# A change to a kernel

A Trainium2 kernel in raw Bass. Each change is traced through the code before it is run; then its result is given, and at the end why.

## The inputs

From the reference program:

~~~python
D_MODEL = 1024
BATCH = 1
SEQ = 256
DEPTH = 2
N_A_LAYERS = DEPTH // 2
N_B_LAYERS = DEPTH - N_A_LAYERS
EPS = 1e-6
N_ADA = 6
MLSTM_HEADS = 4
MLSTM_QK_DIM = D_MODEL // (2 * MLSTM_HEADS)
MLSTM_V_DIM = D_MODEL // MLSTM_HEADS
MLSTM_CHUNK = 64
GATE_SOFTCAP = 15.0
MLSTM_QK_W = MLSTM_HEADS * MLSTM_QK_DIM
MLSTM_V_W = MLSTM_HEADS * MLSTM_V_DIM
MLSTM_PROJ = 2 * MLSTM_QK_W + MLSTM_V_W + D_MODEL + 2 * MLSTM_HEADS
FOX_HEADS = 8
FOX_HEAD_DIM = D_MODEL // FOX_HEADS
Q_BLOCK = 128
PEER_HEADS = 8
PEER_KEYS = 128
PEER_EXPERTS = PEER_KEYS * PEER_KEYS
PEER_QUERY_DIM = 256
PEER_HALF = PEER_QUERY_DIM // 2
PEER_TOPK = 16
PEER_TOKEN_CHUNK = 128
kernel_name = "yoco_mlstm_fox_peer_adaln"
F32 = jnp.float32
_drawn_inputs = setup_inputs
def setup_inputs(seed: int = 0) -> dict:
    key = jax.random.key(seed)
    ks = jax.random.split(key, 26)
    D = D_MODEL
    s = D ** -0.5
    def nrm(k, shape, scale):
        return jax.random.normal(k, shape, F32) * scale
    def gain(k, shape):
        return 1.0 + 0.02 * jax.random.normal(k, shape, F32)
    return {
        "x": nrm(ks[0], (BATCH, SEQ, D), 1.0),
        "c": nrm(ks[1], (BATCH, D), 1.0),
        "ada_w": nrm(ks[2], (DEPTH, D, N_ADA * D), s),
        "ada_b": nrm(ks[3], (DEPTH, N_ADA * D), 0.02),
        "mix_norm": gain(ks[4], (DEPTH, D)),
        "ffn_norm": gain(ks[5], (DEPTH, D)),
        "a_w_in": nrm(ks[6], (N_A_LAYERS, D, MLSTM_PROJ), s),
        "a_b_i": nrm(ks[7], (N_A_LAYERS, MLSTM_HEADS), 0.1),
        "a_b_f": 3.0 + 3.0 * jax.random.uniform(ks[8], (N_A_LAYERS, MLSTM_HEADS), F32),
        "a_h_norm": gain(ks[9], (N_A_LAYERS, D)),
        "a_w_out": nrm(ks[10], (N_A_LAYERS, D, D), s),
        "kv_ada_w": nrm(ks[11], (D, 2 * D), s),
        "kv_ada_b": nrm(ks[12], (2 * D,), 0.02),
        "kv_norm": gain(ks[13], (D,)),
        "kv_w": nrm(ks[14], (D, 2 * D + FOX_HEADS), s),
        "kv_b_f": 2.0 + 0.5 * jax.random.normal(ks[15], (FOX_HEADS,), F32),
        "kv_k_norm": gain(ks[16], (FOX_HEAD_DIM,)),
        "b_w_qo": nrm(ks[17], (N_B_LAYERS, D, 2 * D), s),
        "b_q_norm": gain(ks[18], (N_B_LAYERS, FOX_HEAD_DIM)),
        "b_w_out": nrm(ks[19], (N_B_LAYERS, D, D), s),
        "peer_wq": nrm(ks[20], (DEPTH, D, PEER_HEADS * PEER_QUERY_DIM), s),
        "peer_subkeys": nrm(ks[21], (DEPTH, 2, PEER_KEYS, PEER_HALF), PEER_HALF ** -0.5),
        "peer_u": nrm(ks[22], (DEPTH, PEER_EXPERTS, D), s),
        "peer_v": nrm(ks[23], (DEPTH, PEER_EXPERTS, D), PEER_HEADS ** -0.5),
    }
def setup_inputs(seed=0):
    import zlib
    import numpy as np
    out = dict(_drawn_inputs(seed))
    spreads = {}
    factors = {'a_b_i': 8.0,
     'a_h_norm': 3.208,
     'kv_ada_b': 4.393,
     'kv_norm': 6.573,
     'kv_k_norm': 7.718,
     'b_q_norm': 8.0}
    for name, (base, spread) in spreads.items():
        noise = np.random.default_rng([zlib.crc32(name.encode()), seed]).standard_normal(out[name].shape)
        drawn = base * np.exp(spread * noise) if base else spread * noise
        out[name] = __import__('jax').numpy.asarray(drawn.astype(out[name].dtype))
    for name, factor in factors.items():
        out[name] = (out[name] * factor).astype(out[name].dtype)
    return out
~~~

## The kernel

This version passes the check below. Parts that the changes do not touch are left out, as marked.

~~~python
from contextlib import ExitStack
import concourse.bass as bass
from concourse import mybir
F32 = mybir.dt.float32
F32R = mybir.dt.float32r
U32 = mybir.dt.uint32
ALU = mybir.AluOpType
ACT = mybir.ActivationFunctionType
AX = mybir.AxisListType
P = 128
D = 1024
DC = D // P
T = 256
G = T // P
# ... lines 15 to 29 left out
SEL = PR_H * PR_K
WCOLS = 512
# ... lines 32 to 57 left out
        self.pair = [ctx.enter_context(nc.psum_tensor(f"pair{k}", [P, 1024], F32)) for k in range(4)]
        self.bank = [self.pair[k // 2][:, (k % 2) * 512:(k % 2 + 1) * 512] for k in range(8)]
class Phase:
# ... lines 61 to 68 left out
    def sb(self, name, shape, dt=F32):
        return self.ctx.enter_context(self.nc.sbuf_tensor(f"{self.tag}_{name}", shape, dt))
    def sem(self, name):
        self.sems.append(self.nc.alloc_semaphore(f"{self.tag}_{name}"))
# ... lines 73 to 80 left out
class Project:
    def __init__(self, ph, slots, blocks, order):
        self.slots, self.blocks = slots, blocks
        self.loaded = [ph.sem(f"w_loaded{k}") for k in range(len(slots))]
        self.done = ph.sem("projected")
        self.rank = {unit: n for n, unit in enumerate(order)}
        self.last = {}
        for n, (name, _) in enumerate(order):
            self.last[name] = n + 1
        self.turn, self.before, users = {}, {}, {}
        for name, (_, _, _, slot) in blocks.items():
# ... lines 92 to 94 left out
    def through(self, name, n=0):
        return self.rank[name, n] + 1
    def load(self, eng, name):
        w, col, kind, slot = self.blocks[name]
        if self.before[name] is not None:
            eng.wait_ge(self.done, self.last[self.before[name]])
        rows = "(p c) n -> p c n" if kind == VECTOR else "(c p) n -> p c n"
        eng.dma_start(self.slots[slot], w.rearrange(rows, p=P)[:, :, col:col + WCOLS]
                      ).then_inc(self.loaded[slot], 16)
# ... lines 104 to 113 left out
    def whole(self, eng, name, g, out, xT):
        self.part(eng, name, g, out, xT, 0)
        self.part(eng, name, g, out, xT, 1)
# ... lines 117 to 129 left out
class AdaSum:
    def __init__(self, ph, chip, mats, slots, slot_of):
        self.chip, self.mats, self.slots, self.slot_of = chip, mats, slots, slot_of
        self.loaded = [ph.sem(f"ada_loaded{n}") for n in range(len(slots))]
        self.added = ph.sem("ada_added")
        self.turn = [slot_of[:n].count(slot) for n, slot in enumerate(slot_of)]
        self.before = [max([m for m in range(n) if slot_of[m] == slot], default=None) for n, slot in enumerate(slot_of)]
    def load(self, eng, first, count):
        for n in range(first, first + count):
            m, k = divmod(n, DC)
            w, col, _ = self.mats[m]
            if self.before[n] is not None:
                eng.wait_ge(self.added, self.before[n] + 1)
            eng.dma_start(self.slots[self.slot_of[n]], w.rearrange("(p k) n -> p k n", k=DC)[:, k, col:col + D]
                          ).then_inc(self.loaded[self.slot_of[n]], 16)
    def add(self, eng, first, count):
        for n in range(first, first + count):
            m, k = divmod(n, DC)
            acc, factor, src = self.mats[m][2], self.chip.cs[:, k:k + 1], self.slots[self.slot_of[n]]
            eng.wait_ge(self.loaded[self.slot_of[n]], 16 * (self.turn[n] + 1))
            if k == 0:
                eng.tensor_scalar(acc, src, factor, None, ALU.mult).then_inc(self.added, 1)
            else:
                eng.wait_ge(self.added, n)
                eng.scalar_tensor_tensor(out=acc, in0=src, scalar=factor, in1=acc, op0=ALU.mult, op1=ALU.add
                                         ).then_inc(self.added, 1)
class Behind:
# ... lines 157 to 159 left out
    def upto(self, at):
        while self.at is not None and self.at <= at:
# ... lines 162 to 165 left out
        self.chip, self.diag, self.banks = chip, diag, banks
        self.diag_done, self.spread, self.done = (ph.sem(n) for n in ("gate_diag_done", "gate_spread", "gate_row_done"))
    def dve(self, eng, gate):
        for c in range(DC):
            eng.tensor_scalar(self.diag[:, c * P:(c + 1) * P], self.chip.ident[:, :],
                              self.chip.mod[:, gate + c:gate + c + 1], None, ALU.mult).then_inc(self.diag_done, 1)
    def pe(self, eng, i):
        eng.wait_ge(self.diag_done, DC * (i + 1))
        for half in range(2):
            mm = eng.matmul(self.banks[half][:, :], self.chip.ones[:, :], self.diag[:, half * 512:(half + 1) * 512],
                            start=True, stop=True)
        mm.then_inc(self.spread, 1)
    def act(self, eng, i, row, pair):
        eng.wait_ge(self.spread, i + 1)
        eng.activation(row[:, :], pair[:, :], ACT.Copy).then_inc(self.done, 1)
# ... lines 181 to 187 stand in the diff
    GROUPS = LAYERS * G
    N = GROUPS * SEL
    PAIRS = PR_H // 2
    PER = 2 * PR_K
    BLOCKS = GROUPS * PAIRS
    EDGES = list(range(0, PER, 2 * BATCH)) + list(range(PER, N + 1, BATCH))
    NEAR_AT = 48
    ACT_SHIFT, DVE_SHIFT, POOL_SHIFT = 8, 14, 14 + U_SLOTS
    u_rows = a["peer_u"].rearrange("l e d -> (l e) d")
    v_rows = a["peer_v"].rearrange("l e d -> (l e) d")
    wi, wk, wq = a["a_w_in"][0], a["kv_w"], a["b_w_qo"][0]
    qk_cols, v_cols = ML_H * ML_DK, ML_H * ML_DV
    GATES = 2 * qk_cols + v_cols + D
    with ExitStack() as ctx:
        ph = Phase(nc, ctx, "net")
        bank, pair, x = chip.bank, chip.pair, chip.x
        acc = (pair[0], pair[1])
        work = ph.sb("work", [P, 6 * D])
        A, B, C, Dw, E, F = (work[:, n * D:(n + 1) * D] for n in range(6))
# ... lines 207 to 214 left out
        cols = ph.sb("cols", [P, 4 * N])
# ... lines 216 to 224 left out
        blocks = {"k": (wi, qk_cols, FEATURES, 0), "q": (wi, 0, FEATURES, 1),
                  "v0": (wi, 2 * qk_cols, GROUP, 2), "v1": (wi, 2 * qk_cols + WCOLS, GROUP, 3),
                  "o0": (wi, o_cols, GROUP, 4), "o1": (wi, o_cols + WCOLS, GROUP, 0),
                  "out0": (wo, 0, GROUP, 1), "out1": (wo, WCOLS, GROUP, 2),
                  "wq0": (a["peer_wq"][0], 0, GROUP, 4), "o0b": (wi, o_cols, GROUP, 1),
                  "wq1": (a["peer_wq"][0], WCOLS, GROUP, 3), "out0b": (wo, 0, GROUP, 1)}
        wide = ["wq2", "wq3"] + [f"vec{n}" for n in range(8)]
        for n in range(2, 4):
            blocks[f"wq{n}"] = (a["peer_wq"][0], n * WCOLS, GROUP, 4 - n % 2)
        for n in range(8):
            blocks[f"vec{n}"] = (a["ada_w"][1], G1 * D + n * WCOLS, VECTOR, 4 - n % 2)
        CHAIN = ("K0", "K1", "Q0", "Q1", "V0", "V1", "O0", "O1", "OUT0", "OUT1", "WQ0", "WQ1", "WQ2", "WQ3")
        source = [(wk, 0), (wk, 1), (wq, 0), (wq, 1), (wk, 2), (wk, 3), (wq, 2), (wq, 3), (a["b_w_out"][0], 0),
                  (a["b_w_out"][0], 1)] + [(a["peer_wq"][1], n) for n in range(4)]
        for g in range(G):
            for n, name in enumerate(CHAIN):
# ... lines 241 to 247 stand in the diff
        VECTORS = 8
        so = [v_all[:, (8 + g) * D:(9 + g) * D] for g in range(G)]
        ada_slots = [src[:, n * D:(n + 1) * D] for src in (u_all, v_all) for n in range(8)] + so
        ada = AdaSum(ph, chip, [(a["ada_w"][0], 0, sc0[:, 0:D]), (a["ada_w"][0], D, sc0[:, D:2 * D]),
                                (a["ada_w"][0], 2 * D, cols[:, 0:D]), (a["ada_w"][0], 3 * D, cols[:, D:2 * D]),
                                (a["ada_w"][0], 4 * D, sc0[:, 0:D]), (a["ada_w"][0], 5 * D, sc0[:, D:2 * D]),
                                (a["ada_w"][1], D, row_ffn[:, :]), (a["ada_w"][1], 0, B[:, :]),
                                (a["kv_ada_w"], 0, flat[:, 0:D]), (a["kv_ada_w"], D, flat[:, D:2 * D])],
                     ada_slots, [n if n < 16 else (4, 5, 6, 7, 16, 17)[(n - 16) % 6] if n < 48 else (6, 7, 4, 5)[n % 4]
                                 for n in range(80)])
        ADA = 80
        mq = flat[:, 0:D].rearrange("p (h t) -> p h t", h=ML_H)
        mk = flat[:, D:2 * D].rearrange("p (h t) -> p h t", h=ML_H)
        mv = v[:, :, :].rearrange("p g (h d) -> p g h d", h=ML_H)
        pw = [spare[:, 0:512], diags[:, 0:512], diags[:, 512:1024]]
        ti, tf, soft, Bs = (E[0:ML_H, n * T:(n + 1) * T] for n in range(4))
        ai, M, em = (F[0:ML_H, n * T:(n + 1) * T] for n in range(3))
# ... lines 265 to 268 left out
        dot, act, w = (cols[:, n * N:(n + 1) * N] for n in range(3))
        idx = cols[:, 3 * N:4 * N].rearrange("p (i k) -> p i k", i=BLOCKS).bitcast(U32)
        row = flat[0:1, 0:2 * WCOLS]
# ... lines 272 to 291 left out
        gate = ph.sb("gate", [P, BLOCKS, 2, PR_K])
# ... lines 293 to 296 left out
        Fr = ph.sb("F", [FX_H, T])
# ... lines 298 to 316 left out
        ml_evac, ml_rows, ml_scores, arg_done, pw_done, sd_done, row_ps, num_ps, num_sq, hmean, hroot, y_ready = (
            ph.sem(n) for n in ("ml_evacuated", "ml_rows", "ml_scores", "arg_done", "pw_done", "sd_done", "g1_row_ps",
                                "num_ps", "num_squared", "ml_mean", "ml_root", "ml_y"))
        so_done0, ml_turned, ml_yT = ph.sem("ml_so"), ph.sem("ml_y_turned"), ph.sem("ml_yT")
# ... lines 321 to 347 left out
        RANK = {(0, g, j): r for r, (g, j) in enumerate(FIRST)}
        RANK.update({(1, g, j): 8 + 4 * g + j for g in range(G) for j in range(4)})
        QUERY_AT = {2: 12, 3: 14, 4: 17, 5: 22, 6: 27, 7: 32}
# ... lines 351 to 357 left out
        before = [0, BATCHES[0]]
# ... lines 359 to 368 left out
        def xn_of(layer, g):
            return F if (layer, g) == (0, 1) else C
        @block.sync
        def _(eng):
            eng.dma_start(chip.cs[:, :], a["c"].rearrange("o (p k) -> (o p) k", k=DC)).then_inc(c_in, 16)
            eng.dma_start(wg[:, :, :], wi.rearrange("(c p) n -> p c n", p=P)[:, :, GATES:GATES + 2 * ML_H]
                          ).then_inc(wg_in, 16)
            eng.dma_start(bi[:, :], a["a_b_i"].rearrange("o h -> h o")).then_inc(bias_in, 16)
            eng.dma_start(bfg[:, :], a["a_b_f"].rearrange("o h -> h o")).then_inc(bias_in, 16)
            eng.dma_start(bf[:, :], a["kv_b_f"].rearrange("(h o) -> h o", o=1)).then_inc(f_in, 16)
            eng.wait_ge(ada.added, 10)
            pj.load(eng, "k")
            eng.wait_ge(ada.added, 12)
            pj.load(eng, "q")
            eng.wait_ge(ada.added, 16)
            for name in ("v0", "v1", "o0", "o1", "out0", "out1", "wq0"):
# ... lines 385 to 390 stand in the diff
                for name in CHAIN:
                    pj.load(eng, f"{name}/{g}")
            for g in range(G):
                eng.wait_ge(x_ffn, G + g + 1)
                eng.dma_start(out[g * P:(g + 1) * P, :], x[:, g, :]).then_inc(stored, 16)
            eng.wait_ge(stored, 16 * G)
        @block.gpsimd
        def _(eng):
            ada.load(eng, 0, 2)
            eng.memset(chip.ident[:, :], 0.0).then_inc(pool_step, 1)
            eng.memset(chip.minus_half[:, :], -0.5).then_inc(const_done, 1)
            eng.memset(chip.ones[:, :], 1.0).then_inc(const_done, 1)
            eng.memset(tri[:, :], 0.0).then_inc(pool_step, 1)
            eng.memset(mask[:, :], 0.0).then_inc(pool_step, 1)
# ... lines 405 to 407 left out
            ada.load(eng, 2, 14)
            eng.iota(chip.iota[:, :], [[1, P]], base=0, channel_multiplier=0,
                     allow_small_or_imprecise_dtypes=True).then_inc(const_done, 1)
            eng.affine_select(out=tri[:, :], in_=tri[:, :], compare_op=ALU.is_ge, fill=NEG, base=0,
                              pattern=[[1, P]], channel_multiplier=-1).then_inc(const_done, 1)
            eng.affine_select(out=mask[:, P:T], in_=mask[:, P:T], compare_op=ALU.is_ge, fill=-NEG, base=0,
                              pattern=[[-1, P]], channel_multiplier=1).then_inc(const_done, 1)
            def norm_root(i):
                eng.wait_ge(mean_done, i + 1)
                rsqrt(eng, chip, ss[:, i:i + 1], [P, 1]).then_inc(root_done, 1)
            def mlstm_root(g):
                eng.wait_ge(hmean, g + 1)
                rsqrt(eng, chip, rr[:, g, :], [P, ML_H]).then_inc(hroot, 1)
            eng.wait_ge(const_done, 1)
            norm_root(0)
            norm_root(1)
            ada.load(eng, 16, 37)
# ... lines 425 to 435 stand in the diff
                    yield s + slower(4)
                    norm_root(NORM[1, g, 1])
                    yield s + slower(14)
                    eng.wait_ge(hmean_done, 2 * g + 1)
                    rsqrt(eng, chip, hss[:, :], [P, FX_H]).then_inc(hroot_done, 1)
                    yield s + slower(18)
                    eng.wait_ge(hmean_done, 2 * g + 2)
                    rsqrt(eng, chip, hss[:, :], [P, FX_H]).then_inc(hroot_done, 1)
                    yield s + slower(END[g]) + slower(9)
                    norm_root(NORM[1, g, 2])
            def gather(rows, n, slot, landed):
                i, k = divmod(n, PER)
                eng.indirect_dma_start(slot, None, rows,
# ... lines 449 to 473 stand in the diff
                for c in range(DC):
                    mm = eng.transpose(dst[:, c * P:(c + 1) * P], src[:, c * P:(c + 1) * P], chip.ident[:, :])
                return mm
            def column_sums(src, first, count, to):
                for j in range(count):
                    mm = eng.matmul(to[:, j:j + 1], src[:, (first + j) * P:(first + j + 1) * P], chip.ones[:, 0:1],
                                    start=True, stop=True)
                mm.then_inc(ada_ps, 1)
            eng.wait_ge(ident_done, 1)
            eng.wait_ge(const_done, 2)
            eng.wait_ge(rows_in, 16 * 8)
            eng.transpose(AUX[:, 128:128 + MODS], vecb, chip.ident[0:MODS, 0:MODS])
            eng.transpose(AUX[:, 256:256 + GAINS], vecg, chip.ident[0:GAINS, 0:GAINS]).then_inc(vec_turned, 1)
            eng.wait_ge(sk_in, 16)
# ... lines 488 to 493 left out
            eng.wait_ge(ada.added, DC)
            eng.wait_ge(vec_read, 2)
            column_sums(sc0, 0, DC, AUX[:, 0:DC])
            eng.wait_ge(ada.added, 2 * DC)
# ... lines 498 to 510 left out
            pj.whole(eng, "v0", 0, bank[2], C)
            pj.whole(eng, "v0", 1, bank[3], Dw)
            eng.wait_ge(em_done, 1)
            eng.wait_ge(mod_ready, 1)
            for n, src in enumerate((ai, em)):
# ... lines 516 to 520 left out
            pj.whole(eng, "v1", 0, bank[6], C)
# ... lines 522 to 532 left out
            def sums(g, dst):
                weights = pw[0:1] if g == 0 else pw[1:3]
                eng.wait_ge(sd_done, 1 if g == 0 else 3)
                for h in range(ML_H):
                    for kg in range(g + 1):
                        eng.matmul(dst[:, h * ML_DV:(h + 1) * ML_DV], weights[kg][:, h * P:(h + 1) * P], mv[:, kg, h, :],
                                   start=(kg == 0), stop=(kg == g))
                if g == 1:
                    eng.wait_ge(mod_ready, 2)
                    eng.wait_ge(ada.added, 8 * DC)
                    column_sums(B, 0, DC, AUX[:, 4 * DC:5 * DC])
                for h in range(ML_H):
                    at = 112 + g * ML_H + h
                    for kg in range(g + 1):
                        mm = eng.matmul(AUX[:, at:at + 1], weights[kg][:, h * P:(h + 1) * P], chip.ones[:, 0:1],
                                        start=(kg == 0), stop=(kg == g))
                mm.then_inc(num_ps, 1)
            eng.wait_ge(ml_evac, 4)
            key_scores(0, bank[5], (bank[0],))
            pj.whole(eng, "o0", 0, bank[1], C)
            eng.wait_ge(ml_evac, 7)
            eng.wait_ge(arg_done, 1)
            sums(0, pair[2])
            pj.whole(eng, "o1", 0, bank[6], C)
            eng.wait_ge(ada.added, 4 * DC)
# ... lines 558 to 566 left out
            eng.wait_ge(so_done0, 2)
            key_scores(1, bank[0], (bank[1], bank[6]))
            eng.wait_ge(row_copied, 1)
            eng.wait_ge(ml_yT, 1)
            pj.whole(eng, "out0", 0, bank[2], E)
            pj.whole(eng, "out1", 0, bank[3], E)
            eng.wait_ge(cols_done, 2)
            column_sums(cols, DC, DC, AUX[:, 2 * DC:3 * DC])
            eng.wait_ge(ada.added, 5 * DC)
            column_sums(sc0, 0, DC, AUX[:, 3 * DC:4 * DC])
            eng.wait_ge(sd_done, 3)
            pj.part(eng, "v1", 1, bank[0], Dw, 0)
# ... lines 579 to 584 left out
            def turn_query(r):
# ... lines 586 to 589 left out
                for i in range(4):
                    mm = eng.transpose(bank[4 + r % 2][:, i * P:(i + 1) * P],
                                       (F if r < 2 else Dw)[:, half + i * P:half + (i + 1) * P], chip.ident[:, :])
                mm.then_inc(q_turned, 1)
            def score_keys(r):
                eng.wait_ge(qT_done, r + 1)
                half = (r % 2) * 512
                for i in range(4):
                    mm = eng.matmul(bank[4 + r % 2][:, i * P:(i + 1) * P], E[:, half + i * P:half + (i + 1) * P],
                                    skT[:, (0 if r < 8 else 2) + i % 2, :], start=True, stop=True)
                mm.then_inc(sc_ps, 1)
            def turn_tokens(layer, g):
                turn(pair[2], xn_of(layer, g)).then_inc(tok_turned, 1)
            def turn_half(half):
                for c in range(half * DC // 2, (half + 1) * DC // 2):
                    at = c % (DC // 2) * P
                    mm = eng.transpose(AUX[:, at:at + P], F[:, c * P:(c + 1) * P], chip.ident[:, :])
                mm.then_inc(tok_turned, 1)
            eng.wait_ge(xn_done, 2)
            query(0, "wq0", C, 0)
            query(0, "wq0", C, 1)
            turn_query(0)
            score_keys(0)
            pj.part(eng, "v1", 1, bank[0], Dw, 1)
# ... lines 614 to 637 stand in the diff
                    if r == 2:
                        yield QUERY_AT[2] - 3
                        eng.wait_ge(xs_done, 4)
                        turn(pair[1], B).then_inc(x_turned, 1)
                    yield QUERY_AT[r]
                    if r == 2:
                        eng.wait_ge(xn_done, 4)
                    query(r, f"wq{j}", xn_of(0, g), 0)
                    yield None
                    query(r, f"wq{j}", xn_of(0, g), 1)
                    yield None
                    yield None
                    if r == 3:
                        eng.wait_ge(mod_ready, 3)
                    turn_query(r)
                    yield None
                    yield None
                    score_keys(r)
                yield QUERY_AT[7] + 8
                eng.wait_ge(q_copied, 8)
                turn_half(0)
                yield QUERY_AT[7] + 12
                eng.wait_ge(half_copied, 1)
                turn_half(1)
            def vectors():
# ... lines 663 to 666 left out
                eng.wait_ge(ada.added, ADA)
# ... lines 668 to 672 left out
                for u in range(VECTORS):
# ... lines 674 to 681 left out
                    for j in range(4):
                        at = (u % 2) * WCOLS + j * P
# ... lines 684 to 688 left out
            def chain(g):
# ... lines 690 to 725 left out
                turn(pair[2], Dw).then_inc(h_turned, 1)
# ... lines 727 to 733 left out
                turn(pair[3], Dw).then_inc(h_turned, 1)
                def score(b):
# ... lines 736 to 739 left out
                    for i, h in enumerate(batch_heads(g, b)):
# ... lines 741 to 754 left out
                def attend(b):
# ... lines 756 to 758 left out
                    for i, h in enumerate(batch_heads(g, b)):
# ... lines 760 to 798 left out
                turn(pair[2], Dw).then_inc(y_turned, 1)
# ... lines 800 to 810 left out
                for j in range(5):
# ... lines 812 to 821 left out
                    if j >= 1:
                        yield at + 2
                        score_keys(r - 1)
# ... lines 825 to 834 left out
            for n in range(N):
# ... lines 836 to 847 left out
        def _(eng):
# ... lines 849 to 863 left out
            eng.activation(sig[:, :], chip.cs[:, :], ACT.Sigmoid).then_inc(sig_done, 1)
# ... lines 865 to 875 left out
            def exponent(i):
                eng.wait_ge(diff_done, i + 1)
                eng.activation(gate[:, i, :, :], gate[:, i, :, :], ACT.Exp).then_inc(exp_done, 1)
# ... lines 879 to 887 left out
            evacuate(Dw, pair[1], coef_mix[0], mod_col(0, SH1), 0, DC).then_inc(xT_done, 1)
# ... lines 889 to 899 left out
            for name, dst, banks in (("k", mk, bank[4:6]), ("q", mq, bank[0:2])):
                for n in range(2):
                    eng.wait_ge(pj.done, pj.through(name, n))
                    eng.activation(dst[:, 2 * n:2 * n + 2, :], banks[n][:, :].rearrange("p (h t) -> p h t", h=2), ACT.Copy
                                   ).then_inc(ml_evac, 1)
            def take_values(name, g, at, src):
                eng.wait_ge(pj.done, pj.through(name, g))
                eng.activation(v[:, g, at:at + WCOLS], src[:, :], ACT.Copy).then_inc(ml_evac, 1)
            take_values("v0", 0, 0, bank[2])
            take_values("v0", 1, 0, bank[3])
            take_values("v1", 0, WCOLS, bank[6])
# ... lines 911 to 915 left out
            done.then_inc(pw_done, 1)
            eng.wait_ge(pj.done, pj.through("o0", 0))
            eng.wait_ge(ada.added, 6 * DC)
            eng.activation(so[0][:, 0:WCOLS], bank[1][:, :], ACT.Sigmoid).then_inc(so_done0, 1)
            def head_squares(g, src):
                eng.wait_ge(num_ps, g + 1)
                for h in range(ML_H):
                    done = eng.activation((E, A)[g][:, h * ML_DV:(h + 1) * ML_DV], src[:, h * ML_DV:(h + 1) * ML_DV],
                                          ACT.Square, accum_out=ssq[:, g, h:h + 1])
                done.then_inc(num_sq, 1)
            head_squares(0, pair[2])
            eng.wait_ge(pj.done, pj.through("o1", 0))
            eng.activation(so[0][:, WCOLS:2 * WCOLS], bank[6][:, :], ACT.Sigmoid).then_inc(so_done0, 1)
            eng.wait_ge(row_ps, 1)
            eng.activation(row_mix[:, :], pair[1][:, :], ACT.Copy).then_inc(row_copied, 1)
            def take_y(g, src, dst):
                eng.wait_ge(ml_turned, g + 1)
                for c in range(DC):
                    done = eng.activation(dst[:, c * P:(c + 1) * P], src[:, c * P:(c + 1) * P], ACT.Copy,
                                          scale=chip.gains[:, H_NORM + c:H_NORM + c + 1])
                done.then_inc(ml_yT, 1)
            take_y(0, pair[2], E)
# ... lines 938 to 941 left out
            done.then_inc(pw_done, 1)
# ... lines 943 to 946 left out
            done.then_inc(pw_done, 1)
# ... lines 948 to 953 left out
            def copy_query(r, name, g):
                eng.wait_ge(pj.done, pj.through(name, g))
# ... lines 956 to 958 left out
                eng.activation((F if r < 2 else Dw)[:, half:half + 512], query_bank(r)[:, :], ACT.Copy).then_inc(q_copied, 1)
# ... lines 960 to 970 left out
                eng.wait_ge(tok_turned, layer * (G + 1) + g + 1)
                if layer:
                    eng.wait_ge(dot_done, SEL * (g + 1) + NEAR_AT)
                    eng.wait_ge(tok_near, g + 2)
                eng.activation(x_tok[:, :], pair[2][:, :], ACT.Copy).then_inc(copied, 1)
            def copy_half(half, copied):
                eng.wait_ge(tok_turned, 2 + half)
                eng.wait_ge(dot_done, NEAR_AT)
                eng.wait_ge(tok_near, 1)
                eng.activation(x_tok[:, half * 512:(half + 1) * 512], AUX[:, :], ACT.Copy).then_inc(copied, 1)
            copy_query(0, "wq0", 0)
            copy_turned(0)
            copy_scores(0, sc[0], 0)
            take_values("v1", 1, WCOLS, bank[0])
# ... lines 985 to 1003 stand in the diff
                scale(3, 1)
                yield QUERY_AT[2] - 3
                eng.wait_ge(x_turned, 4)
                evacuate(F, pair[1], coef_ffn[0], mod_col(0, SH2), DC // 2, DC // 2).then_inc(xn_done, 1)
                yield QUERY_AT[2] + 1
                eng.wait_ge(xn_done, 4)
                near_tokens(0)
                for r in range(2, 8):
                    g, j = FIRST[r]
                    yield QUERY_AT[r] + 2
                    copy_query(r, f"wq{j}", g)
                    yield QUERY_AT[r] + 4
                    copy_turned(r)
                    yield QUERY_AT[r] + 6
                    copy_scores(r, sc[g], j)
                yield QUERY_AT[7] + 10
                copy_half(0, half_copied)
                yield QUERY_AT[7] + 13
                copy_half(1, copied)
            def vectors():
# ... lines 1024 to 1026 left out
                for u in range(VECTORS):
                    yield VEC_AT + VEC_EVERY * u + 1
                    eng.wait_ge(pj.done, pj.through(f"vec{u}"))
                    if u >= 2:
                        eng.wait_ge(vec_ps, u - 1)
                    eng.activation(row[0:1, (u % 2) * WCOLS:(u % 2 + 1) * WCOLS], bank[4 + u % 2][0:1, :], ACT.Copy
# ... lines 1033 to 1035 left out
            def chain(g):
# ... lines 1037 to 1061 left out
                eng.wait_ge(pj.done, pj.through(f"K1/{g}"))
                eng.activation(Dw, pair[2][:, :], ACT.Square).then_inc(hsq_done, 1)
                yield s + slower(16)
                eng.wait_ge(pj.done, pj.through(f"Q1/{g}"))
# ... lines 1066 to 1073 left out
                eng.wait_ge(pj.done, pj.through(f"V1/{g}"))
# ... lines 1075 to 1078 left out
                def soft(b):
# ... lines 1080 to 1083 left out
                    for i, h in enumerate(batch_heads(g, b)):
# ... lines 1085 to 1097 left out
                eng.wait_ge(pj.done, pj.through(f"O1/{g}"))
                eng.activation(F, pair[3][:, :], ACT.Sigmoid).then_inc(so_done, 1)
# ... lines 1100 to 1150 left out
            for b, (first, end) in enumerate(zip(EDGES, EDGES[1:])):
                eng.wait_ge(dot_done, end)
                eng.activation(act[:, first:end], dot[:, first:end], ACT.Gelu).then_inc(gelu_done, 1)
                if first % PER == PER // 2 and first // PER + 1 < BLOCKS:
                    exponent(first // PER + 1)
# ... lines 1156 to 1163 left out
        def _(eng):
# ... lines 1165 to 1168 left out
            def top16(rows):
                upper = [step(eng.max(out[..., 0:8], values)) for values, out, _, _ in rows]
                yield
                taken_out = []
                for r, (values, out, index, spare) in enumerate(rows):
# ... lines 1174 to 1179 left out
                for r, (_, out, _, spare) in enumerate(rows):
# ... lines 1181 to 1183 left out
                for r, (_, out, index, spare) in enumerate(rows):
# ... lines 1185 to 1188 left out
            def route(i):
# ... lines 1190 to 1197 left out
                step(eng.tensor_tensor(cand[:, :, :, :],
                                       pair[:, :, 0, :].unsqueeze(3).to_broadcast([P, 2, PR_K, PR_K]),
                                       pair[:, :, 1, :].unsqueeze(2).to_broadcast([P, 2, PR_K, PR_K]), ALU.add))
# ... lines 1201 to 1225 left out
                for half in range(2):
                    eng.wait_ge(dve_step, masked[half])
                    step(eng.tensor_reduce(key[:, half, :].rearrange("p (h k) -> p h k", h=2),
                                           eq[:, half, :, :, :], AX.X, ALU.add))
                    yield
                eng.wait_ge(dve_step, n_step.n)
                eng.wait_ge(dve_step, step(eng.scalar_tensor_tensor(
                    out=key[:, 0, :], in0=key[:, 0, :], scalar=float(PR_KEYS), in1=key[:, 1, :],
                    op0=ALU.mult, op1=ALU.add)))
                eng.tensor_scalar(idx[:, i, :], key[:, 0, :], float(q // G * PR_EXPERTS), None, ALU.add
                                  ).then_inc(idx_done, 1)
            def normalise(i):
                eng.wait_ge(exp_done, i + 1)
                eng.wait_ge(dve_step, step(eng.tensor_reduce(gsum[:, :], gate[:, i, :, :], AX.X, ALU.add)))
                eng.wait_ge(dve_step, step(eng.reciprocal(gsum[:, :], gsum[:, :])))
                eng.wait_ge(dve_step, step(eng.tensor_tensor(
                    gate[:, i, :, :], gate[:, i, :, :], gsum[:, :].unsqueeze(2).to_broadcast([P, 2, PR_K]), ALU.mult)))
            def weigh(b):
                first, end = EDGES[b], EDGES[b + 1]
                cols = slice(first, end)
                i, k = divmod(first, PER)
                eng.wait_ge(gelu_done, b + 1)
                eng.tensor_tensor(w[:, cols], act[:, cols],
                                  gate[:, i, :, :].rearrange("p h k -> p (h k)")[:, k:k + end - first], ALU.mult
                                  ).then_inc(w_done, 1)
# ... lines 1251 to 1258 stand in the diff
            def mean(i):
                eng.wait_ge(ss_done, i + 1)
                eng.tensor_scalar(ss[:, i:i + 1], ss[:, i:i + 1], 1.0 / D, EPS, ALU.mult, ALU.add).then_inc(mean_done, 1)
            def evacuate(dst, src, coef, shift, first, count):
                for c in range(first, first + count):
                    done = eng.tensor_scalar(dst[:, c * P:(c + 1) * P], src[:, c * P:(c + 1) * P], coef[:, c:c + 1],
                                             chip.mod[:, shift + c:shift + c + 1], ALU.mult, ALU.add)
                return done
            def coefficients(dst, scale, gain):
                return eng.scalar_tensor_tensor(out=dst[:, :], in0=chip.mod[:, scale:scale + DC], scalar=1.0,
                                                in1=chip.gains[:, gain:gain + DC], op0=ALU.add, op1=ALU.mult)
            def add_mod(at, src, count):
                return step(eng.tensor_tensor(chip.mod[:, at:at + count], chip.mod[:, at:at + count], src, ALU.add))
            def add_mix(g, y):
                tmp = (A, B)[g]
                eng.wait_ge(dve_step, step(eng.tensor_tensor(tmp, y[:, :], row_mix[:, :], ALU.mult)))
                eng.tensor_tensor(x[:, g, :], x[:, g, :], tmp, ALU.add).then_inc(x_mix, 1)
            def add_ffn(q):
# ... lines 1277 to 1282 left out
                eng.tensor_tensor(x[:, g, :], x[:, g, :], A, ALU.add).then_inc(x_ffn, 1)
            def mlstm_scale(g):
                eng.wait_ge(num_sq, g + 1)
# ... lines 1286 to 1293 left out
                eng.tensor_scalar(r, r, 1.0 / ML_DV, EPS, ALU.mult, ALU.add).then_inc(hmean, 1)
            def mlstm_y(g, src):
# ... lines 1296 to 1298 left out
                eng.wait_ge(so_done0, 2 * (g + 1))
                for h in range(ML_H):
                    at = slice(h * ML_DV, (h + 1) * ML_DV)
                    done = eng.scalar_tensor_tensor(out=dst[:, at], in0=src[:, at], scalar=rr[:, g, h:h + 1],
                                                    in1=so[g][:, at], op0=ALU.mult, op1=ALU.mult)
# ... lines 1304 to 1307 left out
            ada.add(eng, 0, 5)
            mean(0)
            mean(1)
            ada.add(eng, 5, 5)
# ... lines 1312 to 1314 left out
            ada.add(eng, 10, 6)
# ... lines 1316 to 1325 left out
            ada.add(eng, 16, 6)
# ... lines 1327 to 1333 left out
            eng.tensor_tensor(em, Bs, M, ALU.add).then_inc(em_arg, 1)
            ada.add(eng, 22, 18)
# ... lines 1336 to 1338 left out
            ada.add(eng, 40, 4)
# ... lines 1340 to 1343 left out
                                  row_bank[:, :].rearrange("p (h t) -> p h t", h=ML_H), ALU.subtract).then_inc(arg_done, 1)
            def weighed(n, pw_n, score_bank):
                eng.wait_ge(pw_done, pw_n)
                eng.wait_ge(ml_scores, n + 1)
                eng.scalar_tensor_tensor(out=pw[n], in0=score_bank[:, :], scalar=ML_DK ** -0.5, in1=pw[n],
                                         op0=ALU.mult, op1=ALU.mult).then_inc(sd_done, 1)
            eng.wait_ge(const_done, 5)
            masked(1, pw[0], bank[5])
            weighed(0, 1, bank[0])
            ada.add(eng, 44, 5)
            mlstm_scale(0)
            ada.add(eng, 49, 4)
            mlstm_y(0, pair[2])
            ada.add(eng, 53, 1)
            eng.wait_ge(pw_done, 2)
# ... lines 1359 to 1396 stand in the diff
                                  ).then_inc(mod_ready, 1)
                yield ROW_AT - 4
                eng.wait_ge(x_turned, 4)
                rows.dve(eng, mod_col(0, G2))
                yield VEC_END + 1
                eng.wait_ge(vec_ps, VECTORS)
                add_mod(mod_col(1, G1), bank[6][:, 0:4 * DC], 4 * DC)
                add_mod(mod_col(1, SC1), bank[6][:, 4 * DC:5 * DC], DC)
                eng.wait_ge(dve_step, add_mod(KV_SH, bank[6][:, 5 * DC:7 * DC], 2 * DC))
                for coef, at, gain in ((coef_mix[1], mod_col(1, SC1), MIX_NORM + DC), (coef_kv, KV_SC, KV_NORM), (coef_ffn[1], mod_col(1, SC2), FFN_NORM + DC)):
                    last = step(coefficients(coef, at, gain))
                eng.wait_ge(dve_step, last)
                eng.wait_ge(rows.spread, 1)
                rows.dve(eng, mod_col(1, G1))
            def chain(g):
# ... lines 1412 to 1427 left out
                eng.tensor_scalar(mn[:, :], bank[6][0:FX_H, 0:P], bf[:, 0:1], 0.0, ALU.add, ALU.min
# ... lines 1429 to 1434 left out
                scan = eng.tensor_tensor_scan(Fr[:, here], ones, lf[:, :], 0.0, ALU.mult, ALU.add)
                if g == 0:
                    scan.then_inc(F_done, 1)
                else:
                    eng.wait_ge(dve_step, step(scan))
                    eng.tensor_scalar(Fr[:, here], Fr[:, here], Fr[:, P - 1:P], None, ALU.add).then_inc(F_done, 1)
                def head_mean(i, squares):
# ... lines 1442 to 1444 left out
                    eng.wait_ge(dve_step, step(eng.tensor_reduce(
                        hss[:, :], squares.rearrange("p (h d) -> p h d", h=FX_H), AX.X, ALU.add)))
                    eng.tensor_scalar(hss[:, :], hss[:, :], 1.0 / FX_D, EPS, ALU.mult, ALU.add
                                      ).then_inc(hmean_done, 1)
                def head_scale(i, src):
# ... lines 1450 to 1452 left out
                    eng.tensor_tensor(Dw.rearrange("p (h d) -> p h d", h=FX_H),
# ... lines 1454 to 1459 left out
                head_mean(2 * g, Dw)
# ... lines 1461 to 1466 left out
                def logits(b):
# ... lines 1468 to 1473 left out
                    for i, h in enumerate(batch_heads(g, b)):
                        at = slice(half + i * width, half + (i + 1) * width)
                        last = step(eng.scalar_tensor_tensor(out=A[:, at], in0=row_bank[:, i * width:(i + 1) * width],
                                                             scalar=Fcol[:, h:h + 1], in1=mask[:, T - width:T],
                                                             op0=ALU.subtract, op1=ALU.add))
# ... lines 1479 to 1486 left out
                def gate_out(b):
# ... lines 1488 to 1492 left out
                    for i, h in enumerate(batch_heads(g, b)):
                        cut = slice(h * P, (h + 1) * P)
                        done = eng.scalar_tensor_tensor(out=Dw[:, cut], in0=batch_banks(b)[1][:, i * P:(i + 1) * P],
                                                        scalar=rsum[:, h:h + 1], in1=F[:, cut],
# ... lines 1497 to 1516 left out
                eng.wait_ge(pj.done, pj.through(f"OUT1/{g}"))
                eng.wait_ge(dve_step, step(eng.tensor_tensor(A, pair[3][:, :], row_mix[:, :], ALU.mult)))
                eng.tensor_tensor(x[:, g, :], x[:, g, :], A, ALU.add).then_inc(x_mix, 1)
                yield e + slower(8)
                mean(second)
                yield e + slower(12)
                eng.wait_ge(x_turned, second + 1)
                evacuate(C, pair[2], coef_ffn[1], mod_col(1, SH2), 0, DC // 2).then_inc(xn_done, 1)
                if g == 1:
                    yield e + slower(12) + 5 * WQ_EVERY
                    rows.dve(eng, mod_col(1, G2))
            def everything():
                yield from vectors()
                yield from chain(0)
                yield from chain(1)
                yield START[1] + SEL + 1
                add_ffn(2)
            ahead = Behind(routes(), DVE_SHIFT)
# ... lines 1535 to 1540 stand in the diff
                u = ub[n % U_SLOTS]
                if k == NEAR_AT:
                    eng.wait_ge(tok_near, q + 1)
                tokens = x_tok if k < NEAR_AT else acc[(q + 1) % 2]
                eng.scalar_tensor_tensor(out=u, in0=u, scalar=1.0, in1=tokens[:, :], op0=ALU.mult,
                                         op1=ALU.mult, accum_out=dot[:, n:n + 1]).then_inc(dot_done, 1)
                if n == 2 * BATCH:
                    normalise(0)
                if n - 2 in EDGES[1:-1]:
                    weigh(EDGES.index(n - 2) - 1)
                ahead.upto(n)
                if n % PER == PER - 2 and n // PER + 1 < BLOCKS:
                    normalise(n // PER + 1)
                behind.upto(n)
            weigh(len(EDGES) - 2)
# ... lines 1556 to 1578 left out
~~~

## The check

Each version is built for the chip and then run in the instruction-level simulator with its race detector on. The run must end, and the outputs must be finite and agree with the reference within bounds. A version can fail by a data race, a semaphore race, a deadlock, NaN or inf, wrong values, a read of memory that it has not written, or a refusal by the build. The simulator fills memory that was never written with NaN and refuses most reads of bytes that still belong to an earlier tile. The race detector takes semaphore waits and drains, with what follows from them, as order. Queue order serves between TensorE's matmuls and transposes, except in the row-tile case below; on another engine it does not order a compute instruction's write after an earlier compute instruction's read, whatever the distance. It also counts as data races, when nothing orders them, two engines on one PSUM bank and 32-partition quadrant, reads included; two matmuls from different row tiles of one tiling mode into one bank and quadrant; and two Pool instructions in which different Q7 cores both read or both write the same 16 partitions, the cores being counted from each operand's start partition. A wait on an engine's compute instruction covers its earlier compute instructions. Most reads of SBUF or PSUM bytes last written under another tensor's name are refused, padding included.

## Change 1, to the kernel above

~~~diff
--- before.py
+++ after.py
@@ -181,7 +181,9 @@
 def network(nc, chip, a, out):
     U_SLOTS = 8
     V_SLOTS = 10
-    LAG = 12
+    LAG, FIRST_LAG = 12, 26
+    def lag(m):
+        return max(LAG, FIRST_LAG - m // 2) - max(0, m - (N - 48)) // 8
     BATCH = 4
     DIAGS = 16
     LAYERS = 2
@@ -241,7 +243,7 @@
                 blocks[f"{name}/{g}"] = (source[n][0], source[n][1] * WCOLS, GROUP, 4 - n % 2)
         FIRST = [(0, 0), (0, 1), (1, 0), (1, 1), (0, 2), (0, 3), (1, 2), (1, 3)]
         order = [("k", 0), ("k", 1), ("q", 0), ("q", 1), ("v0", 0), ("v0", 1), ("v1", 0), ("o0", 0), ("o1", 0),
-                 ("out0", 0), ("out1", 0), ("wq0", 0), ("v1", 1), ("o1", 1), ("wq1", 0), ("o0b", 1), ("out0b", 1),
+                 ("out0", 0), ("out1", 0), ("wq0", 0), ("v1", 1), ("o1", 1), ("o0b", 1), ("wq1", 0), ("out0b", 1),
                  ("out1", 1)] + [(f"wq{j}", g) for g, j in FIRST[2:]]
         order += [(f"vec{n}", 0) for n in range(8)] + [(f"{name}/{g}", 0) for g in range(G) for name in CHAIN]
         pj = Project(ph, weight_slots, blocks, order)
@@ -385,6 +387,7 @@
                 pj.load(eng, name)
             eng.dma_start(wf[:, :, :], wk.rearrange("(c p) n -> p c n", p=P)[:, :, 2 * D:2 * D + FX_H]
                           ).then_inc(f_in, 16)
+            eng.wait_ge(ada.added, 68)
             for name in ["o0b", "wq1", "out0b"] + wide:
                 pj.load(eng, name)
             for g in range(G):
@@ -425,11 +428,11 @@
             mlstm_root(0)
             ada.load(eng, 53, 15)
             norm_root(2)
-            ada.load(eng, 68, 11)
+            ada.load(eng, 68, 9)
             def roots():
-                yield 12 - POOL_SHIFT
+                yield 13 - POOL_SHIFT
                 mlstm_root(1)
-                yield 26 - POOL_SHIFT
+                yield 28 - POOL_SHIFT
                 norm_root(3)
                 for g in range(G):
                     s = START[g]
@@ -449,25 +452,27 @@
                                        bass.IndirectOffsetOnAxis(ap=idx[:, i, k:k + 1], axis=0)).then_inc(landed, 16)
             behind = Behind(roots(), POOL_SHIFT)
             eng.wait_ge(pj.done, pj.through("o1", 1))
+            m = 0
             for n in range(N + LAG):
                 if n < N:
                     if n % PER == 0:
                         eng.wait_ge(idx_done, n // PER + 1)
                     if n >= U_SLOTS:
                         eng.wait_ge(dot_done, n - U_SLOTS + 1)
+                    if n == 2:
+                        ada.load(eng, ADA - 3, 3)
                     if n == 4:
-                        ada.load(eng, ADA - 1, 1)
                         eng.wait_ge(ada.added, ADA)
                     behind.upto(n)
                     gather(u_rows, n, ub[n % U_SLOTS], u_in[n % U_SLOTS])
-                if n >= LAG:
-                    m = n - LAG
+                while m < N and m + lag(m) <= n:
                     if m == 0:
                         eng.wait_ge(pj.done, pj.through("out1", 1))
                         eng.wait_ge(y_ready, G)
                     if m >= V_SLOTS:
                         eng.wait_ge(summed, m - V_SLOTS + 1)
                     gather(v_rows, m, vb[m % V_SLOTS], v_in[m % V_SLOTS])
+                    m += 1
         @block.tensor
         def _(eng):
             def turn(dst, src):
@@ -614,24 +619,24 @@
             eng.wait_ge(sc_done, 1)
             turn_tokens(0, 0)
             pj.whole(eng, "o1", 1, bank[2], Dw)
+            pj.whole(eng, "o0b", 1, bank[3], Dw)
+            eng.wait_ge(pw_done, 3)
+            eng.wait_ge(ml_evac, 8)
+            sums(1, pair[0])
+            eng.wait_ge(so_done0, 4)
             query(1, "wq1", C, 0)
             query(1, "wq1", C, 1)
             eng.wait_ge(copied, 1)
             turn_query(1)
-            eng.wait_ge(pw_done, 3)
-            eng.wait_ge(ml_evac, 8)
-            sums(1, pair[0])
-            score_keys(1)
-            pj.whole(eng, "o0b", 1, bank[3], Dw)
             eng.wait_ge(y_ready, 2)
             turn(pair[0], B).then_inc(ml_turned, 1)
+            score_keys(1)
+            eng.wait_ge(ml_yT, 2)
+            pj.whole(eng, "out0b", 1, bank[2], F)
+            pj.whole(eng, "out1", 1, bank[3], F)
             eng.wait_ge(sc_done, 2)
             eng.wait_ge(ada.added, 6 * DC)
             column_sums(sc0, DC, DC, bank[5][:, 0:DC])
-            eng.wait_ge(ml_yT, 2)
-            eng.wait_ge(so_done0, 4)
-            pj.whole(eng, "out0b", 1, bank[2], F)
-            pj.whole(eng, "out1", 1, bank[3], F)
             def first_queries():
                 for r in range(2, 8):
                     g, j = FIRST[r]
@@ -985,19 +990,19 @@
             copy_tokens(0, 0)
             eng.wait_ge(pj.done, pj.through("o1", 1))
             eng.activation(so[1][:, WCOLS:2 * WCOLS], bank[2][:, :], ACT.Sigmoid).then_inc(so_done0, 1)
+            eng.wait_ge(pj.done, pj.through("o0b", 1))
+            eng.activation(so[1][:, 0:WCOLS], bank[3][:, :], ACT.Sigmoid).then_inc(so_done0, 1)
+            exponent(0)
+            head_squares(1, pair[0])
             copy_query(1, "wq1", 0)
             copy_turned(1)
-            exponent(0)
-            head_squares(1, pair[0])
+            take_y(1, pair[0], F)
             copy_scores(1, sc[0], 1)
-            eng.wait_ge(pj.done, pj.through("o0b", 1))
-            eng.activation(so[1][:, 0:WCOLS], bank[3][:, :], ACT.Sigmoid).then_inc(so_done0, 1)
-            take_y(1, pair[0], F)
             def near_tokens(q):
                 eng.wait_ge(copied, q + 1)
                 eng.activation(acc[(q + 1) % 2][:, :], x_tok[:, :], ACT.Copy).then_inc(tok_near, 1)
             def first_queries():
-                yield QUERY_AT[2] - 13
+                yield QUERY_AT[2] - 10
                 eng.wait_ge(x_mix, 2)
                 square(3, 1)
                 yield QUERY_AT[2] - 6
@@ -1251,8 +1256,11 @@
             READY = {8: START[0] + slower(END[0]) + slower(20), 12: START[1] + slower(END[1]) + slower(20)}
             READY.update({i: QUERY_AT[RANK[0, i // PAIRS, i % PAIRS]] + 7 for i in range(2, 2 * PAIRS)})
             def routes():
-                yield 1 - DVE_SHIFT
-                for i in range(1, BLOCKS):
+                yield 13 - DVE_SHIFT
+                for n, _ in enumerate(route(1)):
+                    if n % 2:
+                        yield
+                for i in range(2, BLOCKS):
                     if i in READY:
                         yield READY[i]
                     yield from route(i)
@@ -1359,38 +1367,39 @@
             masked(2, pw[2], bank[0])
             weighed(1, 2, bank[1])
             weighed(2, 3, bank[6])
-            ada.add(eng, 54, 10)
+            ada.add(eng, 54, 6)
             eng.wait_ge(pj.done, pj.through("out1", 0))
             eng.wait_ge(row_copied, 1)
             add_mix(0, pair[1])
+            ada.add(eng, 60, 1)
             mean(2)
             eng.wait_ge(ada_ps, 4)
             eng.wait_ge(dve_step, add_mod(mod_col(0, SH2), AUX[:, 2 * DC:4 * DC], 2 * DC))
             coefficients(coef_ffn[0], mod_col(0, SC2), FFN_NORM).then_inc(mod_ready, 1)
-            ada.add(eng, 64, 3)
+            ada.add(eng, 61, 3)
             eng.wait_ge(mod_ready, 2)
             eng.wait_ge(x_turned, 3)
             evacuate(C, pair[2], coef_ffn[0], mod_col(0, SH2), 0, DC // 2).then_inc(xn_done, 1)
-            ada.add(eng, 67, 8)
+            ada.add(eng, 64, 9)
             for _ in route(0):
                 pass
-            ada.add(eng, 75, 5)
+            ada.add(eng, 73, 4)
             def vectors():
-                yield 3 - DVE_SHIFT
+                yield 5 - DVE_SHIFT
                 eng.wait_ge(ada_ps, 5)
                 add_mod(mod_col(1, SH1), AUX[:, 4 * DC:5 * DC], DC)
                 mlstm_scale(1)
-                yield 7 - DVE_SHIFT
+                yield 9 - DVE_SHIFT
                 mlstm_y(1, pair[0])
-                yield 14 - DVE_SHIFT
+                yield 18 - DVE_SHIFT
                 eng.wait_ge(pj.done, pj.through("out1", 1))
                 add_mix(1, pair[1])
-                yield 15 - DVE_SHIFT
+                yield 19 - DVE_SHIFT
                 mean(3)
-                yield 25 - DVE_SHIFT
+                yield 30 - DVE_SHIFT
                 eng.wait_ge(x_turned, 4)
                 evacuate(F, pair[1], coef_ffn[0], mod_col(0, SH2), 0, DC // 2).then_inc(xn_done, 1)
-                yield 27 - DVE_SHIFT
+                yield 31 - DVE_SHIFT
                 eng.wait_ge(ada_ps, 6)
                 at = mod_col(0, G2)
                 eng.tensor_tensor(chip.mod[:, at:at + DC], chip.mod[:, at:at + DC], bank[5][:, 0:DC], ALU.add
@@ -1535,6 +1544,8 @@
             behind = Behind(everything(), DVE_SHIFT)
             for n in range(N):
                 q, k = divmod(n, SEL)
+                if n == 2:
+                    ada.add(eng, ADA - 3, 3)
                 if k == 0:
                     eng.wait_ge(copied, q + 1)
                 eng.wait_ge(u_in[n % U_SLOTS], 16 * (n // U_SLOTS + 1))
~~~

### Trace

1. The diff, hunk by hunk.
 - `network`: `lag(m)` replaces the constant delay between u and v gathers.
 - `order`: `("o0b", 1)` now ranks before `("wq1", 0)`.
 - sync: `wait_ge(ada.added, 68)` before the `o0b`, `wq1`, `out0b` loads.
 - Pool: ada loads 68..76, then 77..79 at n == 2; root times 13 and 28; v gathers in a `while`.
 - PE: `o0b` and `sums(1)` before `query(1)`; the y turn before `score_keys(1)`; outputs before the `sc0` column sums.
 - ACT: the same regrouping; the first yield is `QUERY_AT[2] - 10`.
 - DVE: ada adds re-split, 77..79 at n == 2; later yields; `route(1)` starts at 13, two segments per trip.

2. `lag` by hand. SEL = 128, four groups, so N = 512. m + lag: 0→26, 1→27, 2→27, 9→31, 10→31, 15→34, 28→40, then m + 12 until the tail. At m = 511 lag is 12 − 47//8 = 7, giving 518, below N + LAG = 524. The sum never decreases, except by zero-width steps such as 1 and 2 sharing 27; at a tail step such as 471→483 and 472→483 it also repeats. Every m is issued, in order. `N` is bound before `lag` is called.

3. Ada slots: does a late load collide with a u gather? From 48 on the slot is `(6, 7, 4, 5)[n % 4]`, so 77, 78, 79 use slots 7, 4, 5. Their predecessors are 73, 74, 75, so the loads wait for added 74, 75, 76. DVE adds 61..63, 64..72, then 73..76 before its loop, so 77 are done by then. Pool issues 77..79 at n == 2, before gather 2; DVE adds them before dot 2. Gather 4 is the first into slots 4..7, and `eng.wait_ge(ada.added, ADA)` at n == 4 stands before it. Load 76 (slot 6) needs 73, reached before `route(0)`, so no loop arises with Pool's `idx_done` wait.

4. DVE split totals: 54+6 = 60, 61, 64, 73, 77, 80. `sums(1)` needs `ada.added` 64 and `mod_ready` 2, both given before DVE asks anything of the later PE code. Sync's 68 lies in the 64..72 run, after `x_turned` 3, which does not need `o0b`. The run can reach it.

5. Weight ranks. The PE order is o1, o0b, wq1, out0b, out1, equal to the new `order`. `out0b` reloads slot 1 after o0b, and its `before` wait takes o0b's new rank. Consistent.

6. PSUM on PE. o0b writes bank 3. Earlier `out1` results there were read by `add_mix(0, pair[1])`, which precedes `xn_done` 2 by the square, mean and evacuation chain; PE waited on `xn_done` 2. The query bank function is left out; whichever of banks 2 and 3 it uses, `wait_ge(so_done0, 4)` now precedes `query(1)`. `sums(1, pair[0])` keeps `pw_done` 3, `ml_evac` 8 and its own `sd_done` 3. The y turn into pair[0] follows `y_ready` 2, after DVE's read; ACT's squares precede it through `num_sq`. out0b and out1 into banks 2 and 3 follow `ml_yT` 2, which comes after `copy_query(1)` on ACT. The `sc0` column sums into bank 5 keep `sc_done` 2.

7. F: `copy_query(1)` writes F[512:1024], PE turns it, then `take_y(1, pair[0], F)` overwrites F. Is that ordered? `take_y` waits `ml_turned` 2, raised by a PE turn after `turn_query(1)`; the tensor engine page of the Trainium skill says matmuls complete in program order. Ordered. A in `head_squares(1)` still follows `exponent(0)`, as DVE's add_mix(0) is earlier. B is read by column sums before `num_ps` 2, so `mlstm_y(1)` may rewrite it.

8. Start-up cycles. ACT's `exponent(0)` waits on DVE `route(0)`, which needs only scores copied earlier. DVE trip 5 runs `mlstm_scale(1)`. Pool at 13 has waited `dot_done` 6, so dot 5 is done, and then roots. DVE trip 9 runs `mlstm_y(1)`, needing u up to 9, already gathered. PE turns y, ACT takes y and copies scores 1, then enters its gelu loop. `weigh(0)` is at trip 10, after this. `route(1)` at 13 finds `sc_done` 2 coming. Nothing circular.

9. `route(1)` deadline: `normalise(1)` at trip 30 waits `exp_done` 2, hence route(1)'s `diff_done`. The old start at 1 gave 30 segments by then; 13..30 at two per trip gives 36. The `idx_done` 2 wait at Pool 32 is likewise met no later in segments than before.

10. Is ACT's later square a deadlock? `square(3, 1)` is at 2 + 8 = 10, and waits `x_mix` 2 from DVE trip 18; `mean(3)` waits at 19 with `dot_done` 20. The call to `upto` in ACT's loop is left out. If it passes the batch end, the square runs after batch 8..16, when `gelu_done` 2 already exists for `weigh(1)` at 18: it closes. If it passed the batch start, the square would run after `dot_done` 24 and stall. The printed lines do not show which; no failure can be rested on it. Under the end reading, leaving it at 7 would have stalled `weigh(1)`, which fits the moved number.

11. Same reading, onward. `scale(3, 1)` at 14 waits Pool 28, which needs `dot_done` 21; DVE needs `gelu_done` 3 only at 26. PE's x turn at sum 9 needs v 9 at Pool 31, with `dot_done` 24. DVE 30 waits that turn with 31 dots done. ACT batch 2 ends with `copy_turned(2)`, PE sum 15, v 15 at Pool 34, needing `dot_done` 27; DVE stops only at 34 for gelu 4. Batch 3 ends with query 5, PE sum 28, v 28 at Pool 40, needing 33 dots; DVE stops at 38. `turn_query(3)` waits `mod_ready` 3 at DVE 31, reached before 34. v m ≥ 10 waits `summed` m − 9, whose weights were made: for m = 22 that is sum 12, weighed at 18.

12. Tail: v 511 at 518 waits sum 501, batch ending 504, weighed at trip 506; all u gathers are out by 511. It drains. For v slots 8 and 9, which held `so`, m == 0 waits `y_ready` G at n = 26.

13. Weighing. No fault follows from the printed lines. The riskiest new access is the ada reload into u slots 7, 4, 5 inside the gather loop, closed by `eng.wait_ge(ada.added, ADA)` at n == 4. What remains open is the hidden ACT position in step 10. The forecast is that the run ends with matching outputs.

Verdict before the run: it passes the check (chance of passing: 82 in 100).

### Result

The version failed with a data race.

~~~text
PsumBankConflict: PSUM bank conflict (core 0): DVE READ(pair3) and the earlier PE WRITE(pair3) both use PSUM bank 7, partitions 0-31, and nothing orders them: the earlier instruction is PE instruction #314 and engine DVE is only synchronized with PE instructions through #306.
Prior Instruction I-4828 :  PE Matmult out=[dt.float32@pair3_set+631:[[1024, 128], [1, 1]]] in=[dt.float32@ones_set:[[128, 128], [1, 1]], dt.float32@net_diags_set+896:[[2048, 128], [1, 128]]] start_tensor_calc=False stop_tensor_calc=True tile_size=(128, 128) tile_position=(0, 0)  update:S[net_num_ps]++1
Current Instruction I-10152 : DVE TensorTensor wait:S[net_ada_ps]>=5 out=[dt.float32@mod_set+48:[[112, 128], [1, 8]]] in=[dt.float32@mod_set+48:[[112, 128], [1, 8]], dt.float32@pair3_set+544:[[1024, 128], [1, 8]]] op=AluOpType.add  update:S[net_dve_step]++1
~~~

## Trying a fix

DVE's `add_mod` of `mod_col(1, SH1)` reads AUX columns 32 to 39 (pair3+544, bank 7) on `ada_ps` 5. In `sums(1, pair[0])`, `column_sums(B, ...)` raises that count before eight more matmuls write AUX columns 116 to 119; pair3+631 is the last, column 119, and raises `num_ps` to 2. PE #314 is therefore beyond the covered #306. Before the change, `route(1)` began at 1, ahead of this read at 3; it likely waited for `sc_done` 2, behind `score_keys(1)` and `sums(1)`, and so hid the missing order. Starting it at 13 removed that cover. The read needs PE's last AUX write, which `num_ps` 2 signals; the later start can stay. `mlstm_scale(1)` is covered by `num_sq` 2, and the bank 5 read by `ada_ps` 6 with `mod_ready` 3 guarding reuse.

~~~diff
--- before.py
+++ after.py
@@ -1388,4 +1388,5 @@
                 yield 5 - DVE_SHIFT
                 eng.wait_ge(ada_ps, 5)
+                eng.wait_ge(num_ps, 2)
                 add_mod(mod_col(1, SH1), AUX[:, 4 * DC:5 * DC], DC)
                 mlstm_scale(1)
~~~

The read now follows every AUX matmul of `sums(1)`, so bank 7 is ordered. No circular wait is added: those matmuls need `sd_done` 3, `mod_ready` 2 and `ada.added` 64, all given before DVE's loop, and the next call, `mlstm_scale(1)`, already waits for ACT's squares, which follow `num_ps` 2. The risk is another order that the early `route(1)` supplied, or a stall in ACT's left-out batch positions; the printed readers found are covered, so passing is likely. Chance of passing: 80 in 100.

The patched version passed the check.

The run confirms that waiting for `num_ps` 2 closes the race without a deadlock; the patched version was not run on a chip. It cures the fault and keeps every other line of the change. It gives up only the overlap of this `add_mod` with the last matmuls of `sums(1)`. That `route(1)` waits for `sc_done` 2 was inferred from left-out lines, and the run does not test it. `num_ps` 2 signals the last AUX write of `sums(1)`, not the last that PE makes: `turn_half` writes AUX again later.

## Why change 1 failed

The Trainium skill's PSUM page decides it: a TensorE write and a VectorE read in one bank and quadrant at once raise `PSUM_COLLISION`, even on disjoint columns, with mostly wrong read data. On hardware the run could end with that error and wrong sums if the two overlap.

The trace in hindsight. Step 6 missed the race by omission. It accepted `sums(1, pair[0])` after checking the pair[0] readers and "its own `sd_done` 3", but never followed the writes to `AUX`. Step 8 passed the spot with "DVE trip 5 runs `mlstm_scale(1)`" and skipped the `add_mod` before it. The question left unasked was whether the wait that makes the data valid also keeps PE off the bank.

Step 9 weighed the move of `route(1)` only against the deadlines of `normalise(1)` and Pool's `idx_done` 2, not as lost ordering before trip 5. The move of `score_keys(1)` released nothing here, since it follows `sums(1)` on PE in both versions. Step 13's "No fault follows from the printed lines" and its choice of the ada reload as the riskiest access were therefore wrong. The stall that step 10 left open did not occur in the patched version's run.

To carry over. When a change delays a block or reorders PE work, list the waits that ran before each PSUM read, and check that the remaining waits order every matmul into that bank and quadrant before or after the read, not just the one that wrote the columns read.
